# A change to a kernel

A Trainium2 kernel in raw Bass. Each change is traced through the code before it is run; then its result is given, and at the end why.

## The inputs

From the reference program:

~~~python
D_MODEL = 1024
BATCH = 1
SEQ = 1024
DEPTH = 1
DEC_BATCH = 8
DEC_SEQ = 16
PAST_LEN = 512
CHUNK = 64
N_META = 16
EPS = 1e-6
HGRN_HEADS = 4
HGRN_DK = 128
HGRN_DV = 128
HGRN_WIDTH = HGRN_HEADS * HGRN_DK
ATTN_HEADS = 8
KV_HEADS = 2
HEAD_DIM = 64
GQA_GROUP = ATTN_HEADS // KV_HEADS
ATTN_WIDTH = ATTN_HEADS * HEAD_DIM
KV_WIDTH = KV_HEADS * HEAD_DIM
WINDOW = 128
WINDOW_CHUNKS = WINDOW // CHUNK
MIX_WIDTH = HGRN_WIDTH + ATTN_WIDTH
NUM_BUCKETS = 32
MAX_DISTANCE = 128
N_GROUPS = 4
EXPERTS_PER_GROUP = 8
N_EXPERTS = N_GROUPS * EXPERTS_PER_GROUP
TOP_K = 2
D_FF_EXPERT = 512
MOE_BLOCK = 128
SPLITS = (HGRN_WIDTH, 2 * HGRN_WIDTH, 3 * HGRN_WIDTH, 4 * HGRN_WIDTH,
          4 * HGRN_WIDTH + ATTN_WIDTH, 4 * HGRN_WIDTH + ATTN_WIDTH + KV_WIDTH,
          4 * HGRN_WIDTH + ATTN_WIDTH + 2 * KV_WIDTH, 4 * HGRN_WIDTH + ATTN_WIDTH + 2 * KV_WIDTH + D_MODEL)
IN_COLS = 4 * HGRN_WIDTH + ATTN_WIDTH + 2 * KV_WIDTH + 2 * D_MODEL
~~~

The reference program's inputs, by name, type and shape:

~~~text
x_prompt: float32 [1, 1024, 1024]
x_sample: float32 [8, 16, 1024]
cache_swa_k: float32 [1, 8, 128, 2, 64]
cache_swa_v: float32 [1, 8, 128, 2, 64]
state_hgrn: float32 [1, 8, 4, 128, 128]
meta_tokens: float32 [16, 1024]
rel_bias_table: float32 [32, 8]
hgrn_lower_bounds: float32 [2, 512]
w_norm_mix: float32 [1, 1024]
w_in: float32 [1, 1024, 4864]
hgrn_out_norm: float32 [1, 128]
q_norm: float32 [1, 64]
k_norm: float32 [1, 64]
attn_sinks: float32 [1, 8]
w_branch: float32 [1, 1024, 1024]
w_out: float32 [1, 1024, 1024]
w_norm_ffn: float32 [1, 1024]
w_router_group: float32 [1, 1024, 4]
b_router_group: float32 [1, 4]
w_router_expert: float32 [1, 1024, 32]
b_router_expert: float32 [1, 32]
w_expert_gate: float32 [1, 32, 1024, 512]
w_expert_up: float32 [1, 32, 1024, 512]
w_expert_down: float32 [1, 32, 512, 1024]
~~~

## The kernel

This version passes the check below. Parts that the changes do not touch are left out, as marked.

~~~python
from contextlib import ExitStack
import numpy as np
import concourse.bass as bass
from concourse import mybir
F32 = mybir.dt.float32
I32 = mybir.dt.int32
U32 = mybir.dt.uint32
U8 = mybir.dt.uint8
ALU = mybir.AluOpType
ACT = mybir.ActivationFunctionType
AX = mybir.AxisListType.X
ds = bass.ds
P = 128
D = 1024
KC = D // P
SEQ = 1024
PT = SEQ // P
ST = PT
MT = PT + 1
NT = PT + 1
STREAMS, SLEN = 8, 16
META = 16
TOK = SEQ + STREAMS * SLEN + META
H = 4
HW = H * P
AH, KVH, HD = 8, 2, 64
G = AH // KVH
WIN = 128
NE, NG, EPG = 32, 4, 8
# ... lines 30 to 44 left out
UNITS = NE // 4 * 3
# ... lines 46 to 52 left out
def host_constants():
    eye = np.eye(P, dtype=np.float32)
# ... lines 55 to 74 left out
    before = (s < t).astype(np.float32)
    stream_of = (np.arange(P)[:, None] // SLEN == np.arange(STREAMS)[None]).astype(np.float32)
    rows = np.broadcast_to(np.arange(P, dtype=np.float32), (P, P)).copy()
# ... lines 78 to 90 left out
    def sb(self, name, shape, dt=F32):
        return self.ctx.enter_context(self.nc.sbuf_tensor(name, shape, dt))
    def sem(self, name):
        return self.ctx.enter_context(self.nc.semaphore(name))
def project(nc, A, T, ps):
    with ExitStack() as ctx:
# ... lines 97 to 142 left out
        rows = lambda t: META if t == MT else P
        cols = lambda t: (t * P, t * P + rows(t))
# ... lines 145 to 147 left out
        T.used = [s_eye, s_vec, s_keep, s_rstd, s_xs, s_xt, s_xn, s_job, s_exp, s_f, s_kin, s_ln, s_save, s_tb, s_rv, s_vd] + x_in + w_in + s_free
# ... lines 149 to 253 left out
        def _(act):
# ... lines 255 to 279 left out
            for j, (b, kind, a, s) in enumerate(jobs):
# ... lines 281 to 286 left out
                if a == MT and kind in ("hv", "akv"):
                    dst = T.v if kind == "hv" else T.akv
# ... lines 289 to 389 left out
def recur(nc, A, T, ps):
    with ExitStack() as ctx:
# ... lines 392 to 402 left out
        S = m.sb("S", [P, HW])
# ... lines 404 to 425 left out
        s_o = m.sem("r_o")
# ... lines 427 to 439 left out
        sst, qm, vm = by_stream(T.kT), by_stream(T.qT), by_stream(T.bT)
# ... lines 441 to 448 left out
        T.s_states = s_sw
# ... lines 450 to 476 left out
        T.used_r = [s_const, s_eb, s_dl, s_dle, s_qe, s_kc, s_kd, s_kt, s_kdn, s_dd, s_e, s_qk, s_lv, s_m, s_ma, s_o, s_su,
                    s_s, s_sq, s_ss, s_r, s_y, s_yt, s_mx, s_out, s_zw, s_st, s_qm, s_vm, s_so, s_sn, s_sw, s_wgt, s_hg, s_he,
                    s_sg, s_gj, s_ge, s_gs, s_gw, s_aj, s_ac, s_aw] + s_xt
# ... lines 480 to 574 left out
            def tile(i, n):
                if isinstance(i, int) and i == PT - 1:
                    prepare(ST, 0, SLEN)
                else:
                    prepare(i + 1, 1 - n)
                output_gate(i)
# ... lines 581 to 594 left out
        def _(act):
# ... lines 596 to 632 left out
            def queries(i):
                act.wait_ge(s_aj, i + 1)
                if later(i, 1):
                    act.wait_ge(s_aw, 16 * i)
                act.copy(aqs, psa[:, :]).then_inc(s_ac, 1)
# ... lines 638 to 675 left out
            def tile(i, n):
                last = isinstance(i, int) and i == ST
                act.activation(ebl[:, n, :], heads(T.bT[:, i, :])[:, :, P - 1], ACT.Exp)
                for l in range(SLEVELS if last else LEVELS):
                    level(i, l)
                    if l == 0:
                        act.wait_ge(s_kt, i + 2)
                        if later(i, 1):
                            act.wait_ge(s_su, i + 1)
                        act.copy(kdn[:, :], psy[:, :]).then_inc(s_kdn, 1)
                        if later(i, 1):
                            squares(i - 1)
                    if l == 1 and later(i, 1):
                        merge_gate(i - 1, psg)
                    if l == 2 and later(i, 1):
                        scales(i - 1)
                        queries(i - 1)
                    if l == 3 and not last:
                        decays(i + 1, 1 - n)
                    if l == 4 and later(i, 1):
                        mixed(i - 1)
                    if l == 5:
                        output_gate(i)
                if last:
                    mixed(i - 1)
                    act.wait_ge(s_m, i * MD + SLEVELS + 1)
                    diagonal().then_inc(s_ma, 1)
                    queries(i)
                    output_gate(i)
                else:
                    far_levels(i)
# ... lines 707 to 714 left out
        def _(dve):
# ... lines 716 to 764 left out
            def square_sums(i):
                dve.wait_ge(s_sq, i + 1)
                dve.tensor_reduce(ss[:, :], heads(sq[:, :]), AX, ALU.add).then_inc(s_ss, 1)
# ... lines 768 to 786 left out
            def tile(i, n):
                last = isinstance(i, int) and i == ST
                levels = SLEVELS if last else LEVELS
                if last:
                    dve.wait_ge(s_o, PT)
                    dve.memset(near[:, :, :], 0.0)
                    dve.memset(M[:, :], 0.0)
                    dve.drain()
                for l in range(levels):
                    if l + 1 < levels:
                        difference(i, l + 1)
                    operands(i, l)
                    if l == 0 and later(i, 1):
                        dve.wait_ge(s_o, i)
                    if l < MD:
                        near_level(i, l)
                    if l == 1 and later(i, 1):
                        square_sums(i - 1)
                    if l == 2 and later(i, 1):
                        state(i - 1, 1 - n)
                    if l == 3 and later(i, 1):
                        outputs(i - 1)
                if last:
                    near_level(i, levels)
                else:
                    difference(i + 1, 0)
# ... lines 813 to 824 left out
        def _(pe):
# ... lines 826 to 853 left out
            def queries(i, b, k):
                if k == 0:
                    if isinstance(i, int) and i == 0:
                        pe.wait_ge(T.s_waq, 16)
                    if later(i, 1):
                        pe.wait_ge(s_ac, i)
                mm = pe.matmul(psa[:, :], XK(b, k), T.waq[:, k, :], start=(k == 0), stop=(k == KC - 1))
                if k == KC - 1:
                    mm.then_inc(s_aj, 1)
# ... lines 863 to 966 left out
def attend(nc, A, T, ps):
    with ExitStack() as ctx:
        m = Memory(nc, ctx)
        RW = KVH * HD
        SK = WIN + META + SLEN
        far, sink, window, bmeta, qgain, kgain, sfar = T.far, T.sink, T.window, T.bmeta, T.qgain, T.kgain, T.sfar
# ... lines 973 to 980 left out
        kss = m.sb("kss", [P, (MT + 1) * KVH])
        big = m.sb("big", [P, STREAMS * SK])
        kT = m.sb("kTall", [P, TOK])
# ... lines 984 to 990 stand in the diff
        pmT = m.sb("pmT", [P, P])
        one = m.sb("one", [P, KVH])
        mx = m.sb("mx", [P, AH])
        dens = m.sb("dens", [P, 2, AH])
        den = dens[:, 0, :]
        es = m.sb("es", [P, AH])
# ... lines 997 to 1009 left out
        s_p = m.sem("a_p")
# ... lines 1011 to 1014 left out
        s_ma = m.sem("a_ma")
# ... lines 1016 to 1024 stand in the diff
        pairs = lambda ap: ap.rearrange("p (k g) -> p k g", k=KVH)
        ksT = m.sb("ksT", [P, STREAMS, SK])
        wts = big[:, 0:STREAMS * SK].rearrange("p (j n) -> p j n", n=SK)
# ... lines 1028 to 1031 left out
        GJ = 3
        gb = m.sb("gb", [P, GJ, 512])
# ... lines 1034 to 1041 stand in the diff
        s_xt = [m.sem(f"a_xt{n}") for n in range(2)]
        s_gj = m.sem("a_gj")
# ... lines 1044 to 1053 left out
        def _(sp):
            sp.wait_ge(T.s_states, 16 * H)
            with nc.allow_non_contiguous_dma(reason="small tables"):
# ... lines 1057 to 1062 left out
                for cache, out in ((A.cache_swa_k, A.k_sample), (A.cache_swa_v, A.v_sample)):
                    sp.dma_start(out[0, :, 0:WIN - SLEN], cache[0, :, SLEN:WIN]).then_inc(s_out, 16)
                for h in range(AH):
                    rows = slice(h * SLEN, (h + 1) * SLEN)
                    sp.dma_start(sbias[rows, 0:WIN], bass.AP(V.tensor, h * RELS + 127, [[SKEW, SLEN], [1, WIN]])).then_inc(s_sb, 16)
                    sp.dma_start(sbias[rows, WIN + META:SK],
                                 bass.AP(V.tensor, h * RELS + 255, [[SKEW, SLEN], [1, SLEN]])).then_inc(s_sb, 16)
                sp.dma_start(sfar[:, 0:1], bass.AP(V.tensor, 0, [[RELS, AH], [0, SLEN], [1, 1]])).then_inc(s_sb, 16)
# ... lines 1071 to 1077 stand in the diff
                sp.dma_start(T.g_dram[t, :, 0:GJ * 512], gb[:, :, :].rearrange("p j n -> p (j n)")).then_inc(s_gw, 16)
            def load(t, number, buf):
# ... lines 1080 to 1083 left out
            with nc.allow_non_contiguous_dma(reason="small tables"):
                for j in range(STREAMS):
                    sp.dma_start(vmn[META:META + SLEN, j, :],
                                 T.akv[j * SLEN:(j + 1) * SLEN, ST, RW:2 * RW]).then_inc(s_sv, 16)
                    sp.dma_start(vmn[0:META, j, :], T.akv[0:META, MT, RW:2 * RW]).then_inc(s_sv, 16)
                sp.dma_start(A.v_prompt[0, 0].rearrange("w k d -> w (k d)"), T.akv[:, PT - 1, RW:2 * RW]).then_inc(s_out, 16)
                for j in range(STREAMS):
                    sp.dma_start(A.v_sample[0, j, WIN - SLEN:WIN].rearrange("w k d -> w (k d)"),
                                 T.akv[j * SLEN:(j + 1) * SLEN, ST, RW:2 * RW]).then_inc(s_out, 16)
                sp.wait_ge(s_k, 4)
                sp.dma_start(A.k_prompt[0, 0].rearrange("w k d -> w (k d)"), T.akv[:, PT - 1, 0:RW]).then_inc(s_out, 16)
                for j in range(STREAMS):
                    sp.dma_start(A.k_sample[0, j, WIN - SLEN:WIN].rearrange("w k d -> w (k d)"),
                                 T.akv[j * SLEN:(j + 1) * SLEN, ST, 0:RW]).then_inc(s_out, 16)
# ... lines 1098 to 1108 left out
            sp.wait_ge(s_o, PT)
# ... lines 1110 to 1113 left out
        def _(pool):
            w_in = A.w_in[0].rearrange("(k p) n -> p k n", p=P)
            pool.dma_start(wg[2][:, :, :], w_in[:, :, C_GA + 512:C_GA + D]).then_inc(s_wg[2], 16)
            pool.memset(one[:, :], 1.0)
            pool.memset(vm[:, :], 0.0).then_inc(s_z, 1)
            pool.drain()
# ... lines 1120 to 1129 stand in the diff
                                       one[:, :].unsqueeze(2).to_broadcast([P, KVH, META]), ALU.mult).then_inc(s_pm, 1)
            meta(0, first=True)
# ... lines 1132 to 1138 stand in the diff
        @block.scalar
        def _(act):
# ... lines 1141 to 1143 left out
            act.activation(qn[0:META, 0:RW], keys[0:META, MT, :], ACT.Square).then_inc(s_k, 1)
# ... lines 1145 to 1148 left out
            def norm(i):
# ... lines 1150 to 1152 left out
                act.activation(qss[:, :], qss[:, :], ACT.Exp, scale=-0.5).then_inc(s_ql, 1)
            def gate(number, j, bank):
                if j == 0 and (not isinstance(number, int) or number):
                    act.wait_ge(s_gw, 16 * number)
                act.wait_ge(s_gj, GJ * number + j + 1)
                act.activation(gb[:, j, :], ps[2 + bank][:, :], ACT.Exp, scale=-1.0).then_inc(s_ge, 1)
                act.drain()
                act.activation(gb[:, j, :], gb[:, j, :], ACT.Ln, bias=1.0)
                act.drain()
                act.activation(gb[:, j, :], gb[:, j, :], ACT.Exp, scale=-1.0).then_inc(s_gs, 1)
            def operands(i, n, reused=True):
                if reused:
                    act.wait_ge(s_s, (i - 1) * G)
# ... lines 1166 to 1172 left out
            def sample_operands():
                act.wait_ge(s_s, (PT - 1) * G)
                act.wait_ge(s_qt, ST + 1)
                act.copy(qs[:, ST % 2, :].rearrange("p (j g s) -> p g j s", g=G, s=SLEN),
# ... lines 1177 to 1184 stand in the diff
                    for k in range(KVH):
# ... lines 1186 to 1213 stand in the diff
            square(0)
            act.activation(kss[:, 0:NT * KVH], kss[:, 0:NT * KVH], ACT.Ln, scale=1.0 / HD, bias=T.eps[:, :])
            act.activation(kss[0:META, NT * KVH:], kss[0:META, NT * KVH:], ACT.Ln, scale=1.0 / HD, bias=T.eps[0:META, :])
            act.drain()
            act.activation(kss[:, 0:NT * KVH], kss[:, 0:NT * KVH], ACT.Exp, scale=-0.5)
            act.activation(kss[0:META, NT * KVH:], kss[0:META, NT * KVH:], ACT.Exp, scale=-0.5).then_inc(s_k, 1)
# ... lines 1220 to 1222 left out
            for n in range(3):
                act.wait_ge(s_ktp, n + 1)
                w = 512 if n < 2 else P + META
                act.copy(kT[:, 512 * n:512 * n + w], ps[(0, 1, 6)[n]][:, 0:w]).then_inc(s_kte, 1)
            act.drain()
            for n in range(2):
                act.copy(kw[:, n, 0:META], kT[:, SEQ + P:TOK])
            for n in range(2):
                act.wait_ge(s_sk, n + 1)
# ... lines 1232 to 1237 stand in the diff
                tile(2 * i - 1, 1)
                tile(2 * i, 0)
# ... lines 1240 to 1248 left out
            for n in range(2):
                act.copy(ptc[:, 4 * n:4 * n + 4, :], ps[4 + n][:, :].rearrange("p (j n) -> p j n", n=P))
# ... lines 1251 to 1260 stand in the diff
            dve.wait_ge(s_k, 1)
            dve.tensor_reduce(kss[:, 0:NT * KVH], sqk, AX, ALU.add)
            dve.tensor_reduce(kss[0:META, NT * KVH:], qn[0:META, 0:RW].rearrange("p (k n) -> p k n", n=HD), AX, ALU.add)
            dve.drain().then_inc(s_k, 1)
            dve.wait_ge(s_qq, 1)
            dve.tensor_reduce(qss[:, :], qsq.rearrange("p (h n) -> p h n", n=HD), AX, ALU.add).then_inc(s_qr, 1)
# ... lines 1267 to 1284 left out
            def square_sums(i):
                dve.wait_ge(s_qq, i + 1)
                dve.tensor_reduce(qss[:, :], qsq.rearrange("p (h n) -> p h n", n=HD), AX, ALU.add).then_inc(s_qr, 1)
            def queries(i):
                q = T.aq[:, i, :].rearrange("p (k g n) -> p k g n", k=KVH, n=HD)
                qq = qn[:, :].rearrange("p (g k n) -> p k g n", k=KVH, n=HD)
                if not isinstance(i, int) or i:
                    dve.wait_ge(s_qt, i)
                dve.wait_ge(s_ql, i + 1)
                dve.tensor_tensor(qq, q, pairs(qss[:, :]).unsqueeze(3).to_broadcast([P, KVH, G, HD]), ALU.mult)
                dve.drain()
                qh = qn[:, :].rearrange("p (h n) -> p h n", n=HD)
                dve.tensor_tensor(qh, qh, qgain[:, :].unsqueeze(1).to_broadcast([P, AH, HD]), ALU.mult)
                dve.drain().then_inc(s_qn, 1)
            def softmax(i, g, first=False):
                dve.wait_ge(s_s, i * G + g + 1)
                if g >= 2 or not first:
                    dve.wait_ge(s_pt, i * G + g - 1)
                    dve.wait_ge(s_pm, i * G + g - 1)
                for k in range(KVH):
                    h, raw, out = k * G + g, ps[k], sc[:, g % 2, k, :]
                    if first:
                        dve.tensor_tensor(out[:, 0:META], raw[:, 0:META], bmeta[:, h, :], ALU.add)
                        dve.memset(out[:, META:META + P], NEG)
                        dve.tensor_tensor(out[:, META + P:], raw[:, META + P:KEYS], bias[:, h, META + P:], ALU.add)
                    else:
                        dve.tensor_tensor(out, raw[:, 0:KEYS], bias[:, h, :], ALU.add)
                dve.drain()
                mg = pairs(mx[:, :])[:, :, g]
                dve.tensor_reduce(mg, sc[:, g % 2, :, :], AX, ALU.max)
                dve.drain()
# ... lines 1316 to 1346 stand in the diff
                              window[:, :].unsqueeze(1).to_broadcast([P, AH, 2 * P]), ALU.add)
# ... lines 1348 to 1358 stand in the diff
            dve.wait_ge(s_ss, 1)
# ... lines 1360 to 1366 stand in the diff
            dve.drain()
            dve.tensor_scalar(mx[:, :], mx[:, :], sfar[:, 1:2], -1.0, ALU.max, ALU.mult).then_inc(s_ss, 1)
# ... lines 1369 to 1385 left out
            dve.tensor_tensor(T.mg[:, 0:512], T.gt[:, 0, 0, 0, :], T.gt[:, 0, 0, 1, :], ALU.add).then_inc(T.s_mg, 1)
            dve.wait_ge(s_ss, 8)
            for n in range(2):
                for k in range(KVH):
                    rows = slice(64 * k, 64 * k + 64)
                    src = ps[4 + n][rows, :].rearrange("p (j n) -> p j n", n=P)[:, :, 64 * k:64 * k + 64]
                    for c in range(2):
                        dve.tensor_tensor(on2[rows, 4 * n:4 * n + 4, 64 * c:64 * c + 64], src,
                                          den[rows, 4 * n:4 * n + 4].unsqueeze(2).to_broadcast([64, 4, 64]), ALU.mult)
# ... lines 1395 to 1404 stand in the diff
            def scores(i, g, n):
                if g or not isinstance(i, int) or i:
                    pe.wait_ge(s_m, i * G + g)
                if g == 0:
                    pe.wait_ge(s_qs, i + 1)
                for k in range(KVH):
                    rows = slice(64 * k, 64 * k + 64)
# ... lines 1412 to 1414 left out
            def gate(number, n, j, k):
                if k == 0:
                    if j == 0 and (not isinstance(number, int) or number):
                        pe.wait_ge(s_xt[n], 8 * (number - n) + 16 * n)
                    if j >= 2 or not isinstance(number, int) or number:
                        pe.wait_ge(s_ge, GJ * number + j - 1)
                own = isinstance(number, int) and number == 0
                x = xst[:, k // 4, k % 4 * P:(k % 4 + 1) * P] if own else xt[:, n, k * P:(k + 1) * P]
                mm = pe.matmul(ps[2 + (n + j) % 2][:, :], x, wg[j][:, k, :],
                               start=(k == 0), stop=(k == KC - 1))
                if k == KC - 1:
                    mm.then_inc(s_gj, 1)
# ... lines 1427 to 1433 stand in the diff
                        w = sc[:, g % 2, k, :]
                        pe.transpose(ps[4 + k][:, P:2 * P], w[:, META:META + P], T.eye[:, :])
                        last = pe.transpose(ps[4 + k][:, 2 * P:3 * P], w[:, META + P:], T.eye[:, :])
                    last.then_inc(s_pt, 1)
                    if g + 1 < G:
                        scores(i, g + 1, n)
# ... lines 1440 to 1446 stand in the diff
                        if g == G - 1 and f == FILL // 2 - 1:
                            pe.wait_ge(s_pm, i * G + G)
                            pe.wait_ge(s_pa, i * G + G)
                            if not first:
# ... lines 1451 to 1475 stand in the diff
                    gate(0, 0, j, k)
            first_gate(0)
# ... lines 1478 to 1484 left out
            pe.wait_ge(s_sc, 16)
            for j in range(STREAMS):
# ... lines 1487 to 1493 stand in the diff
            first_gate(2)
            tile(0, 0, first=True)
            with pe.Fori(1, PT // 2) as i:
                tile(2 * i - 1, 1)
# ... lines 1498 to 1505 stand in the diff
                    last = pe.matmul(ps[2 * c + g][:, :], T.mixT[:, 0, kk * P:(kk + 1) * P], (T.wb, T.wb1)[c][:, kk, :],
                                     start=(k == 0), stop=(k == H - 1))
                return last
# ... lines 1509 to 1519 stand in the diff
            for j in range(STREAMS):
                last = pe.transpose(ps[4 + j // 4][:, (j % 4) * P:(j % 4 + 1) * P], wts[:, j, 0:WIN], T.eye[:, :])
            last.then_inc(s_ss, 1)
            pe.wait_ge(s_mo, PT)
            for j in range(STREAMS):
                last = pe.transpose(ps[6 + j // 4][0:META + SLEN, (j % 4) * P:(j % 4 + 1) * P],
# ... lines 1526 to 1532 stand in the diff
            for j in range(STREAMS):
                o = ps[4 + j // 4][:, (j % 4) * P:(j % 4 + 1) * P]
                pe.matmul(o, ptc[:, j, :], cv[:, j, :], start=True, stop=False)
# ... lines 1536 to 1542 stand in the diff
def merge(nc, A, T, ps):
    with ExitStack() as ctx:
        m = Memory(nc, ctx)
        at = lambda name, shape, offset, dt=F32: nc.alloc_sbuf_tensor_at(name, shape, dt, offset=offset)
        wb = [T.wb, T.wb1]
# ... lines 1548 to 1550 left out
        mg = T.mg
# ... lines 1552 to 1581 left out
        vm = tiny("o_vm", [P, 8])
# ... lines 1583 to 1630 left out
        def _(sp):
# ... lines 1632 to 1642 left out
            for s in range(STEPS):
                if here(s + 1):
                    gates(s + 1)
                if here(s - 2):
                    sp.wait_ge(s_h, s - 1)
                    dst = A.y_sample.rearrange("b s d -> (b s) d") if s - 2 == ST else A.y_prompt[0, (s - 2) * P:(s - 1) * P, :]
# ... lines 1649 to 1740 left out
        def _(dve):
# ... lines 1742 to 1750 left out
            def half(t, c):
                n = t % 2
                cols = slice(c * 512, c * 512 + 512)
# ... lines 1754 to 1770 left out
            def rows(t):
# ... lines 1772 to 1822 left out
            def residual(t):
                dve.wait_ge(s_po, t + 1)
                dve.wait_ge(s_hr[t % RING], 16 * (t // RING + 1))
                for c in range(2):
                    cols = slice(c * 512, c * 512 + 512)
# ... lines 1828 to 1914 left out
def experts(nc, A, T, ps):
    with ExitStack() as ctx:
# ... lines 1917 to 1953 left out
        shared = lambda g: unit_experts(3 * g)[1]
        @block.sync
        def _(sp):
            def gate(dst, e, sem):
                sp.dma_start(dst[:, :, :], A.w_expert_gate[0, e].rearrange("(p k) f -> p k f", k=KC)).then_inc(sem, 16)
            def up(dst, e, sem):
# ... lines 1960 to 1966 stand in the diff
                if u + 2 < UNITS:
                    sp.wait_ge(s_g, u + 1)
# ... lines 1969 to 2002 left out
        def _(act):
# ... lines 2004 to 2011 left out
            for u in range(UNITS + 1):
                if here(u):
# ... lines 2014 to 2018 left out
                    act.activation(act_[:, :], act_[:, :], ACT.Ln, bias=1.0)
# ... lines 2020 to 2026 stand in the diff
                    act.wait_ge(s_hp, u)
                    if u >= 2:
                        act.wait_ge(s_d, u - 1)
                    act.copy(hT[:, :], ps[6][:, :]).then_inc(s_hc, 1)
                    if j == 2 and u + 1 < UNITS:
                        act.wait_ge(s_u, u + 1)
                        act.dma_start(T.fu[:, :, :], A.w_expert_up[0, shared(g + 1)].rearrange("(p k) f -> p k f", k=KC)).then_inc(T.s_fu, 16)
                    if j == 0 and u < UNITS:
                        act.wait_ge(s_d, u)
                        act.dma_start(T.fd[:, :, :], A.w_expert_down[0, shared(g)].rearrange("(p k) f -> p k f", k=FF // P)).then_inc(T.s_fd, 16)
# ... lines 2037 to 2100 left out
        def _(pe):
# ... lines 2102 to 2114 left out
            for u in range(UNITS + 1):
# ... lines 2116 to 2142 left out
                if here(u - 1):
# ... lines 2144 to 2149 left out
                    for c in range(2):
                        cols = slice(c * 512, c * 512 + 512)
# ... lines 2152 to 2309 left out
        T = Names()
        ps = [ctx.enter_context(nc.psum_tensor(f"ps{i}", [P, 512], F32)) for i in range(8)]
        m = Memory(nc, ctx)
        T.eye = m.sb("eye", [P, P])
        T.eps = m.sb("eps", [P, 1])
        T.s_const = m.sem("s_const")
        T.s_whg = m.sem("whg_in")
        T.s_waq = m.sem("waq_in")
        T.s_aq0 = m.sem("aq0_in")
        T.s_aq = m.sem("aq_in")
        T.wnT = m.sb("wnT", [P, KC])
        T.ones, T.cum = m.sb("ones", [P, P]), m.sb("cum", [P, NE])
        T.slots, T.idx = m.sb("slots", [P, UNITS, 2]), m.sb("idx", [P, UNITS], I32)
        T.n_over, T.over_e, T.over_q = m.sb("n_over", [P, 1], I32), m.sb("over_e", [P, OVER], I32), m.sb("over_q", [P, OVER], I32)
        T.spare = m.sb("spare", [P, 36])
        internal = lambda name, shape: nc.dram_tensor(name, shape, F32, kind="Internal").ap()
        T.xn_dram = internal("xn_dram", [NT, P, D])
        T.g_dram = internal("g_dram", [NT, P, 2 * D])
        T.aq_dram = internal("aq_dram", [NT, P, AH * HD])
        T.x_dram = internal("x_dram", [NT * P, D])
        T.tab = internal("tab", [NT * P * NE, 2])
        at = lambda name, shape, offset, dt=F32: nc.alloc_sbuf_tensor_at(name, shape, dt, offset=offset)
        w_shape, d_shape = [P, KC, FF], [P, FF // P, D]
        T.eg = [at("eg0", w_shape, 149984), at("eg1", w_shape, 18400)]
        T.eu = [at("eu0", w_shape, 166368), at("eu1", w_shape, 34784)]
        T.ed = [at("ed0", d_shape, 117216), at("ed1", d_shape, 51168)]
        T.fg = [at("fg0", w_shape, 84448), at("fg1", w_shape, 133600)]
        T.fu, T.fd = at("fu", w_shape, 100832), at("fd", d_shape, 182752)
        T.s_eg, T.s_eu, T.s_ed = ([m.sem(f"e_{w}{n}") for n in range(2)] for w in ("wg", "wu", "wd"))
        T.s_fg = [m.sem(f"e_fg{n}") for n in range(2)]
        T.s_fu, T.s_fd = m.sem("e_fu"), m.sem("e_fd")
        T.s_slots = m.sem("e_slots")
        T.s_xs = [m.sem(f"e_xs{n}") for n in range(2)]
        T.s_add = m.sem("e_add")
        T.xs = at("xs", [P, 2, D], 199136)
        T.s_wg0 = m.sem("a_wg0")
        T.wg0 = at("wg0", [P, KC, 512], 84448)
        T.wg1 = at("wg1", [P, KC, 512], 212960)
        T.s_wg1 = m.sem("a_wg1")
        T.kgain, T.qgain = at("kgain", [P, HD], 141888), at("qgain", [P, HD], 142144)
        T.sink, T.sfar, T.far = at("sink", [P, AH], 142400), at("sfar", [P, 2], 142432), at("far", [P, AH], 142464)
        T.bmeta, T.window = at("bmeta", [P, AH, META], 142496), at("window", [P, 2 * P], 162368)
        T.s_tab = m.sem("a_tab")
        T.wb1, T.s_wb1 = at("wb1", [P, KC, 512], 84448), m.sem("wb1_in")
        T.wo = [at("wo0", [P, KC, 512], 182752), at("wo1", [P, KC, 512], 212960)]
        T.s_wo = [m.sem(f"m_wo{c}") for c in range(2)]
        T.gt, T.mg = at("gt", [P, 2, 2, 2, 512], 55776), at("mg", [P, D], 199136)
        T.s_gt0, T.s_pb, T.s_mg = m.sem("m_gt0"), m.sem("m_pb"), m.sem("m_mg")
        T.relv_dram = internal("relv_dram", (1, AH * RELS))
        T.V = internal("relv_rows", (P, AH * RELS))
        wide = m.sb("wide", [P, KC * TOK])
        T.xnT = wide[:, :].rearrange("p (k n) -> p k n", k=KC)
        T.mixT = wide[:, 0:NT * 2 * HW].rearrange("p (t n) -> p t n", t=NT)
        with ExitStack() as mix:
            m = Memory(nc, mix)
            T.akv = m.sb("akv", [P, MT + 1, 4 * HD])
# ... lines 2366 to 2381 left out
            T.wb = m.sb("wb", [P, KC, 512])
# ... lines 2383 to 2400 left out
    A = Names()
    A.x_prompt = given("x_prompt")
    A.x_sample = given("x_sample")
    A.cache_swa_k = given("cache_swa_k")
    A.cache_swa_v = given("cache_swa_v")
    A.state_hgrn = given("state_hgrn")
    A.meta_tokens = given("meta_tokens")
    A.rel_bias_table = given("rel_bias_table")
    A.hgrn_lower_bounds = given("hgrn_lower_bounds")
    A.w_norm_mix = given("w_norm_mix")
    A.w_in = given("w_in")
    A.hgrn_out_norm = given("hgrn_out_norm")
    A.q_norm = given("q_norm")
    A.k_norm = given("k_norm")
    A.attn_sinks = given("attn_sinks")
    A.w_branch = given("w_branch")
    A.w_out = given("w_out")
    A.w_norm_ffn = given("w_norm_ffn")
    A.w_router_group = given("w_router_group")
    A.b_router_group = given("b_router_group")
    A.w_router_expert = given("w_router_expert")
    A.b_router_expert = given("b_router_expert")
    A.w_expert_gate = given("w_expert_gate")
    A.w_expert_up = given("w_expert_up")
    A.w_expert_down = given("w_expert_down")
    A.c_eye = given("c_eye")
    A.c_masks = given("c_masks")
    A.c_keep = given("c_keep")
    A.c_bucket = given("c_bucket")
    A.c_window = given("c_window")
    A.c_before = given("c_before")
    A.c_stream = given("c_stream")
    A.c_rows = given("c_rows")
    A.c_tokens = given("c_tokens")
    A.c_group = given("c_group")
    A.c_tab = given("c_tab")
    A.y_prompt = returned("y_prompt")
    A.y_sample = returned("y_sample")
    A.k_prompt = returned("k_prompt")
    A.v_prompt = returned("v_prompt")
    A.s_prompt = returned("s_prompt")
    A.k_sample = returned("k_sample")
# ... lines 2443 to 2447 left out
~~~

## The check

Each version is built for the chip and then run in the instruction-level simulator with its race detector on. The run must end, and the outputs must be finite and agree with the reference within bounds. A version can fail by a data race, a semaphore race, a deadlock, NaN or inf, wrong values, a read of memory that it has not written, or a refusal by the build. The simulator fills memory that was never written with NaN and refuses most reads of bytes that still belong to an earlier tile.

## Change 1, to the kernel above

~~~diff
--- before.py
+++ after.py
@@ -984,7 +984,7 @@
         kw = m.sb("kw", [P, 2, KEYS])
         qs = m.sb("qs", [P, 2, AH * HD])
         qss = m.sb("qss", [P, AH])
-        pt = m.sb("pt", [P, KVH, 2 * P])
+        vm = m.sb("vm", [P, AH * HD])
         m.sb("past_window", [P, 320])
         sc = m.sb("sc", [P, 2, KVH, KEYS])
         pm = m.sb("pm", [P, KVH, G, META])
@@ -1016,9 +1016,9 @@
         s_z = m.sem("a_z")
         s_vm = m.sem("a_vm")
         s_o = m.sem("a_o")
-        s_es = m.sem("a_es")
+        s_nr = m.sem("a_nr")
+        s_vw = m.sem("a_vw")
         s_on = m.sem("a_on")
-        s_ot = m.sem("a_ot")
         s_mo = m.sem("a_mo")
         s_out = m.sem("a_out")
         keys = T.akv[:, :, 0:RW]
@@ -1034,8 +1034,8 @@
         m.sb("past_wg2", [P, 4720])
         wg = [T.wg0, T.wg1, nc.alloc_sbuf_tensor_at("wg2", [P, KC, 512], F32, offset=182752)]
         xt = m.sb("xt", [P, 2, D])
-        vm = m.sb("vm", [P, AH * HD])
-        on = m.sb("on", [P, AH * HD])
+        pt = m.sb("pt", [P, KVH, 2, 2, P])
+        vw = m.sb("vw", [P, 2, RW])
         xst = T.mixT[:, 0:2, HW:]
         qsq = big[:, 0:AH * HD]
         s_wg = [T.s_wg0, T.s_wg1, m.sem("a_wg2")]
@@ -1071,7 +1071,8 @@
                 sp.wait_ge(s_z, 1)
                 for h in range(AH):
                     k = h // G
-                    sp.dma_start(vm[h * META:(h + 1) * META, h * HD:(h + 1) * HD],
+                    c = h % G * P + k * HD
+                    sp.dma_start(vm[h * META:(h + 1) * META, c:c + HD],
                                  T.akv[0:META, MT, RW + k * HD:RW + (k + 1) * HD]).then_inc(s_vm, 16)
             def store(t, number):
                 sp.wait_ge(s_gs, GJ * number + GJ)
@@ -1120,10 +1121,16 @@
             pool.wait_ge(s_b, 16)
             for sem in T.used_r:
                 pool.sem_clear(sem)
-            pool.dma_start(T.wb[:, :, :], A.w_branch[0].rearrange("(k p) n -> p k n", p=P)[:, :, 0:512]).then_inc(T.s_wb, 16)
+            def branch_weights(dst, cols, sem):
+                pool.dma_start(dst[:, 0:H, :], A.w_branch[0, 0:HW].rearrange("(k p) n -> p k n", p=P)[:, :, cols]).then_inc(sem, 16)
+                for k in range(KVH):
+                    first = HW + k * G * HD
+                    pool.dma_start(dst[64 * k:64 * k + 64, H:, :],
+                                   A.w_branch[0, first:first + G * HD].rearrange("(g d) n -> d g n", d=HD)[:, :, cols]).then_inc(sem, 16)
+            branch_weights(T.wb, slice(0, 512), T.s_wb)
             def meta(i, first=False):
                 for g in range(G):
-                    pool.wait_ge(s_p, i * G + g + 1)
+                    pool.wait_ge(s_nr, i * G + g + 1)
                     if g == 0 and not first:
                         pool.wait_ge(s_mt, i)
                     pool.tensor_tensor(pm[:, :, g, :], sc[:, g % 2, :, 0:META],
@@ -1132,7 +1139,7 @@
             with pool.Fori(1, PT) as i:
                 meta(i)
             pool.wait_ge(s_gj, GJ * PT + 1)
-            pool.dma_start(T.wb1[:, :, :], A.w_branch[0].rearrange("(k p) n -> p k n", p=P)[:, :, 512:]).then_inc(T.s_wb1, 16)
+            branch_weights(T.wb1, slice(512, D), T.s_wb1)
             for n, c in enumerate((1, 0)):
                 pool.wait_ge(s_gj, GJ * PT + 2 + n)
                 pool.dma_start(T.wo[c][:, :, :], A.w_out[0].rearrange("(k p) n -> p k n", p=P)[:, :, c * 512:c * 512 + 512]).then_inc(T.s_wo[c], 16)
@@ -1177,8 +1184,8 @@
                          ps[7][:, :].rearrange("p (g j s) -> p g j s", g=G, s=SLEN))
                 act.drain().then_inc(s_qs, 1)
             def finish(i):
-                act.wait_ge(s_ot, i + 1)
-                act.copy(T.mixT[:, i, HW:], ps[7][:, :]).then_inc(s_mo, 1)
+                act.wait_ge(s_o, i + 1)
+                act.copy(T.mixT[:, i, HW:], ps[6][:, :]).then_inc(s_mo, 1)
             def tile(i, n, first=False, last=False):
                 for g in range(G):
                     act.wait_ge(s_m, i * G + g + 1)
@@ -1186,28 +1193,31 @@
                         h = k * G + g
                         act.activation(sc[:, g % 2, k, :], sc[:, g % 2, k, :], ACT.Exp, bias=mx[:, h:h + 1],
                                        accum_out=dens[:, n, h:h + 1])
+                    eg = pairs(es[:, :])[:, :, g]
+                    act.activation(eg, eg, ACT.Exp)
                     act.drain().then_inc(s_p, 1)
                     if g == 1:
                         norm(i + 1)
+                    elif g == 3:
+                        gate(i + 1, 1, n)
                     act.wait_ge(s_pt, i * G + g + 1)
                     for k in range(KVH):
-                        act.copy(pt[:, k, :], ps[4 + k][:, P:3 * P])
+                        act.copy(pt[:, k, :, g % 2, :], ps[4 + k][:, P:3 * P].rearrange("p (b q) -> p b q", q=P))
                     act.drain().then_inc(s_pa, 1)
                     if g == 0:
+                        if not first:
+                            finish(i - 1)
+                            act.copy(vw[:, n, :], T.akv[:, i, RW:2 * RW]).then_inc(s_vw, 1)
                         square(i + 1)
                         gate(i, 2, n)
                     elif g == 1:
-                        if not first:
-                            finish(i - 1)
                         gate(i + 1, 0, 1 - n)
                     elif g == 2:
                         if last:
                             sample_operands()
                         else:
                             operands(i + 1, 1 - n, not first)
-                        gate(i + 1, 1, n)
                     else:
-                        act.activation(es[:, :], es[:, :], ACT.Exp).then_inc(s_es, 1)
                         act.wait_ge(s_mt, i + 1)
                         act.copy(pmT[:, :], ps[4][:, 0:P]).then_inc(s_ma, 1)
             act.wait_ge(s_k, 2)
@@ -1232,6 +1242,7 @@
                 act.copy(ksT[:, 4 * n:4 * n + 4, 0:WIN], ps[4 + n][:, :].rearrange("p (j n) -> p j n", n=P))
             act.copy(ksT[:, :, WIN:WIN + META], kT[:, SEQ + P:TOK].unsqueeze(1).to_broadcast([P, STREAMS, META]))
             act.copy(ksT[:, :, WIN + META:], kT[:, SEQ:SEQ + P].rearrange("p (j s) -> p j s", s=SLEN)).then_inc(s_sk, 1)
+            act.copy(vw[:, 0, :], T.akv[:, 0, RW:2 * RW])
             operands(0, 0, reused=False)
             tile(0, 0, first=True)
             with act.Fori(1, PT // 2) as i:
@@ -1251,10 +1262,10 @@
             act.drain().then_inc(s_ss, 1)
             act.wait_ge(s_ss, 9)
             for n in range(2):
-                for odd in range(2):
-                    rows = slice(64 * odd, 64 * odd + 64)
-                    act.copy(T.mixT[rows, ST, HW:].rearrange("p (c j s) -> p c j s", c=4, s=SLEN)[:, :, 4 * n:4 * n + 4, :],
-                             ps[6 + n][rows, :].rearrange("p (j c o s) -> p o c j s", j=4, c=4, o=2)[:, odd])
+                for k in range(KVH):
+                    rows = slice(64 * k, 64 * k + 64)
+                    act.copy(T.mixT[rows, ST, HW:].rearrange("p (g j s) -> p g j s", g=G, s=SLEN)[:, :, 4 * n:4 * n + 4, :],
+                             ps[6 + n][rows, :].rearrange("p (j k g s) -> p k g j s", j=4, k=KVH, g=G)[:, k])
         @block.vector
         def _(dve):
             sqk = big[:, 0:NT * RW].rearrange("p (t k n) -> p (t k) n", k=KVH, n=HD)
@@ -1316,31 +1327,28 @@
                 dve.tensor_tensor(mg, mg, pairs(sink[:, :])[:, :, g], ALU.max)
                 dve.drain()
                 dve.tensor_scalar(mg, mg, -1.0, None, ALU.mult)
-                if g == G - 1:
-                    dve.drain()
-                    dve.tensor_tensor(es[:, :], sink[:, :], mx[:, :], ALU.add)
+                dve.drain()
+                dve.tensor_tensor(pairs(es[:, :])[:, :, g], pairs(sink[:, :])[:, :, g], mg, ALU.add)
                 dve.drain().then_inc(s_m, 1)
-            def finish(i, n, first=False):
-                d = dens[:, n, :]
-                dve.wait_ge(s_es, i + 1)
-                dve.tensor_tensor(d, d, es[:, :], ALU.add)
+            def normalize(i, g, n):
+                d = pairs(dens[:, n, :])[:, :, g]
+                dve.wait_ge(s_p, i * G + g + 1)
+                dve.tensor_tensor(d, d, pairs(es[:, :])[:, :, g], ALU.add)
                 dve.drain()
                 dve.reciprocal(d, d)
                 dve.drain()
-                dve.wait_ge(s_o, i + 1)
-                if not first:
-                    dve.wait_ge(s_ot, i)
-                dve.tensor_tensor(on[:, :].rearrange("p (h n) -> p h n", n=HD), ps[6][:, :].rearrange("p (h n) -> p h n", n=HD),
-                                  d.unsqueeze(2).to_broadcast([P, AH, HD]), ALU.mult).then_inc(s_on, 1)
-            def tile(i, n, first=False, second=False):
-                softmax(i, 0, first)
-                if not first:
-                    finish(i - 1, 1 - n, second)
-                softmax(i, 1, first)
-                square_sums(i + 1)
-                softmax(i, 2, first)
-                queries(i + 1)
-                softmax(i, 3, first)
+                for k in range(KVH):
+                    w = sc[:, g % 2, k, :]
+                    dve.tensor_scalar(w, w, dens[:, n, k * G + g:k * G + g + 1], None, ALU.mult)
+                dve.drain().then_inc(s_nr, 1)
+            def tile(i, n, first=False):
+                for g in range(G):
+                    softmax(i, g, first)
+                    if g == 1:
+                        square_sums(i + 1)
+                    elif g == 2:
+                        queries(i + 1)
+                    normalize(i, g, n)
             queries(0)
             dve.wait_ge(s_b, 16)
             dve.tensor_tensor(bias[:, :, META:], bias[:, :, META:],
@@ -1348,11 +1356,10 @@
             dve.tensor_copy(bias[:, :, 0:META], far[:, :].unsqueeze(2).to_broadcast([P, AH, META]))
             dve.drain()
             tile(0, 0, first=True)
-            tile(1, 1, second=True)
+            tile(1, 1)
             with dve.Fori(1, PT // 2) as i:
                 tile(2 * i, 0)
                 tile(2 * i + 1, 1)
-            finish(PT - 1, 1)
             dve.wait_ge(s_sb, 16 * (2 * AH + 1))
             dve.tensor_copy(sbias[:, WIN:WIN + META], sfar[:, 0:1].to_broadcast([P, META]))
             dve.drain()
@@ -1360,7 +1367,7 @@
             for n in range(3):
                 js = slice(3 * n, min(3 * n + 3, STREAMS))
                 w = js.stop - js.start
-                dve.tensor_tensor(wts[:, js, :], ps[4 + n][:, 0:w * SK].rearrange("p (j n) -> p j n", n=SK),
+                dve.tensor_tensor(wts[:, js, :], ps[(4, 5, 7)[n]][:, 0:w * SK].rearrange("p (j n) -> p j n", n=SK),
                                   sbias[:, :].unsqueeze(1).to_broadcast([P, w, SK]), ALU.add)
             dve.drain()
             dve.tensor_reduce(mx[:, :], wts, AX, ALU.max)
@@ -1395,10 +1402,8 @@
             dve.drain().then_inc(s_on, 1)
         @block.tensor
         def _(pe):
-            def queries(i, reused=True):
+            def queries(i):
                 pe.wait_ge(s_qn, i + 1)
-                if reused:
-                    pe.wait_ge(s_mo, i - 1)
                 for g in range(G):
                     last = pe.transpose(ps[7][:, g * P:(g + 1) * P], qn[:, g * P:(g + 1) * P], T.eye[:, :])
                 last.then_inc(s_qt, 1)
@@ -1427,7 +1432,7 @@
             FILL = GJ * KC // G
             def tile(i, n, first=False, last_=False):
                 for g in range(G):
-                    pe.wait_ge(s_p, i * G + g + 1)
+                    pe.wait_ge(s_nr, i * G + g + 1)
                     if g or not first:
                         pe.wait_ge(s_pa, i * G + g)
                     for k in range(KVH):
@@ -1440,7 +1445,7 @@
                     elif not last_:
                         scores(i + 1, 0, 1 - n)
                     if g == 2:
-                        queries(i + 1, not first)
+                        queries(i + 1)
                     for f in range(FILL):
                         j, k = divmod(g * FILL + f, KC)
                         gate(i + 1, 1 - n, j, k)
@@ -1451,25 +1456,22 @@
                                 pe.wait_ge(s_ma, i)
                             pe.transpose(ps[4][:, 0:P], pm[:, :, :, :].rearrange("p k g m -> p (k g m)"),
                                          T.eye[:, :]).then_inc(s_mt, 1)
-                    if g == 0 and not first:
-                        pe.wait_ge(s_on, i)
-                        normalized()
+                    if g % 2 == 0:
+                        continue
+                    if g == 1 and not first:
+                        pe.wait_ge(s_vw, i)
                     pe.wait_ge(s_pa, i * G + g + 1)
-                    for k in range(KVH):
-                        h = k * G + g
-                        o = ps[6][:, h * HD:(h + 1) * HD]
-                        c = slice(RW + k * HD, RW + (k + 1) * HD)
-                        if not first:
-                            pe.matmul(o, pt[:, k, 0:P], T.akv[:, i - 1, c], start=(h == 0), stop=False)
-                        pe.matmul(o, pt[:, k, P:], T.akv[:, i, c], start=(first and h == 0), stop=False)
+                    two = slice(2 * P * (g // 2), 2 * P * (g // 2 + 1))
+                    for b in range(1 if first else 0, 2):
+                        for k in range(KVH):
+                            pe.matmul(ps[6][64 * k:64 * k + 64, two], vw[:, n if b else 1 - n, k * HD:(k + 1) * HD],
+                                      pt[:, k, b, :, :], start=(g == 1 and (first or b == 0)), stop=False)
                 pe.wait_ge(s_ma, i + 1)
                 if first:
                     pe.wait_ge(s_vm, 16 * AH)
-                pe.matmul(ps[6][:, :], pmT[:, :], vm[:, :], start=False, stop=True).then_inc(s_o, 1)
-            def normalized():
-                for c in range(4):
-                    last = pe.transpose(ps[7][:, c * P:(c + 1) * P], on[:, c * P:(c + 1) * P], T.eye[:, :])
-                last.then_inc(s_ot, 1)
+                for c in range(G):
+                    last = pe.matmul(ps[6][:, c * P:(c + 1) * P], vm[:, c * P:(c + 1) * P], pmT[:, :], start=False, stop=(c == G - 1))
+                last.then_inc(s_o, 1)
             def first_gate(j):
                 pe.wait_ge(s_wg[j], 16)
                 for k in range(KC):
@@ -1487,7 +1489,7 @@
                 last = pe.transpose(ps[4 + j // 4][:, (j % 4) * P:(j % 4 + 1) * P], ck[:, j, :], T.eye[:, :])
                 if j % 4 == 3:
                     last.then_inc(s_sk, 1)
-            queries(0, reused=False)
+            queries(0)
             pe.wait_ge(s_kte, 3)
             pe.wait_ge(s_sk, 3)
             scores(0, 0, 0)
@@ -1498,8 +1500,6 @@
                 tile(2 * i, 0)
             tile(PT - 1, 1, last_=True)
             pe.wait_ge(s_qs, ST + 1)
-            pe.wait_ge(s_on, PT)
-            normalized()
             def branch(c, g):
                 for k in range(H):
                     kk = g * H + k
@@ -1509,11 +1509,11 @@
             for j in range(STREAMS):
                 for k in range(KVH):
                     rows = slice(64 * k, 64 * k + 64)
-                    last = pe.matmul(ps[4 + j // 3][rows, (j % 3) * SK:(j % 3 + 1) * SK],
+                    last = pe.matmul(ps[(4, 5, 7)[j // 3]][rows, (j % 3) * SK:(j % 3 + 1) * SK],
                                      qs[rows, ST % 2, j * G * SLEN:(j + 1) * G * SLEN],
                                      ksT[rows, j, :], start=True, stop=True)
             last.then_inc(s_ss, 1)
-            pe.wait_ge(T.s_wb, 16)
+            pe.wait_ge(T.s_wb, 48)
             branch(0, 0)
             branch(0, 1).then_inc(T.s_pb, 1)
             pe.wait_ge(s_ss, 3)
@@ -1526,7 +1526,7 @@
                                     wts[:, j, WIN:SK], T.eye[:, :])
             last.then_inc(s_ss, 1)
             pe.wait_ge(s_ge, GJ * NT)
-            pe.wait_ge(T.s_wb1, 16)
+            pe.wait_ge(T.s_wb1, 48)
             branch(1, 0)
             pe.wait_ge(s_ss, 7)
             pe.wait_ge(s_sv, 16 * 2 * STREAMS + 16)
@@ -1536,7 +1536,7 @@
                 last = pe.matmul(o, ptm[:, j, :], vmn[:, j, :], start=False, stop=True)
             last.then_inc(s_ss, 1)
             branch(1, 1).then_inc(T.s_pb, 1)
-            pe.wait_ge(s_on, PT + 1)
+            pe.wait_ge(s_on, 1)
             for j in range(STREAMS):
                 last = pe.transpose(ps[6 + j // 4][:, (j % 4) * P:(j % 4 + 1) * P], on2[:, j, :], T.eye[:, :])
             last.then_inc(s_ss, 1)
@@ -1960,7 +1960,6 @@
                 sp.dma_start(dst[:, :, :], A.w_expert_up[0, e].rearrange("(p k) f -> p k f", k=KC)).then_inc(sem, 16)
             def down(dst, e, sem):
                 sp.dma_start(dst[:, :, :], A.w_expert_down[0, e].rearrange("(p k) f -> p k f", k=FF // P)).then_inc(sem, 16)
-            gate(T.fg[1], shared(1), T.s_fg[1])
             sp.dma_start(ids[:, :], A.c_rows).then_inc(s_ids, 16)
             for u in range(UNITS):
                 g, j, n = u // 3, u % 3, u % 2
@@ -2020,7 +2019,7 @@
                     act.drain()
                     act.activation(act_[:, :], act_[:, :], ACT.Exp, scale=-1.0).then_inc(s_sg, 1)
                 g, j = u // 3, u % 3
-                if j == 1 and g >= 1 and 3 * g + 3 < UNITS:
+                if j == 1 and 3 * g + 3 < UNITS:
                     e = shared(g + 1)
                     act.dma_start(T.fg[(g + 1) % 2][:, :, :], A.w_expert_gate[0, e].rearrange("(p k) f -> p k f", k=KC)).then_inc(T.s_fg[(g + 1) % 2], 16)
                 if here(u - 1):
~~~

### Trace

1. The diff, hunk by hunk.
- `pt` (512 words) gives its place to `vm` (512 words).
- `s_es`, `s_ot` go; `s_nr`, `s_vw` come.
- After `xt`, `vm` and `on` give way to `pt [P,KVH,2,2,P]` and `vw [P,2,RW]`.
- SP: `vm` columns become `h % G * P + k * HD`.
- Pool: branch weights in three DMAs each; `meta` waits on `s_nr`.
- ACT: `finish` reads `ps[6]`; `tile` exponentiates `es` per g, fills `pt` slot `g % 2` and `vw`, moves a gate; the sample copy is reordered.
- DVE: `normalize` per g replaces `finish`; sample scores come from banks 4, 5, 7.
- PE: transposed output product in `ps[6]`; `normalized` goes; waits become 48 and `s_on` 1.
- Experts: the initial `fg[1]` load moves from SP to ACT at u=1.

2. Space. Removed after `xt`: 2048+2048 bytes. Added: `pt` 4096, `vw` 1024. Growth is 1024. If `xt` starts where `wg2` ends, 182752+16384=199136, then +8192=207328, +4096=211424, +1024=212448, below `wg1` at 212960. The padding's own start is in left-out lines, but it exists to clear `wg2`, so the sum is plausible, with 512 bytes to spare. `vm` has the old `pt` size, so `past_window` does not move.

3. Does `pool.memset(vm...)` at the start now hit bytes still in use? The old `pt` was first written in tile 0; `vm` is written at once, while SP alone waits `T.s_states, 16 * H`. `past_window` must cover 162368..163392 with 1280 bytes, so `vm` lies at about 160064..162368. Whether the state stores of `recur` read from there depends on left-out allocations. Undecided; it remains a risk.

4. Layout of the new product. Output rows `64 * k : 64 * k + 64` are head dims. At g=1 `two` is 0:256 and `pt` slots 0,1 hold g=0,1; at g=3 `two` is 256:512 and the slots hold g=2,3. So `ps[6][64k+d, g*128+q]` is head k*4+g. `branch_weights` puts `w_branch[HW + k*256 + g*64 + d]` at row 64k+d, block H+g: the same head and dim. `vm` puts head h at rows h*16 and columns g*128+k*64; with `pmT` rows ordered (k g m), each block c sums only g=c. All consistent.

5. Written bits. For i>0, g=1, b=0, start is true once for rows 0..63 and once for 64..127. The Trainium skill's PSUM page says this clears the whole bank on the written quadrants. The two k outputs lie in different quadrants, so neither clears the other. b=1 accumulates. At g=3 the columns 256:512 have clear bits: b=0 overwrites, b=1 adds. Tile 0 has only b=1 with start true at g=1, then an overwrite at g=3. The meta matmuls add to all four blocks. Only c=3 has stop; that page says the last flag has no effect.

6. Can PE overwrite `ps[6]` before ACT has read it? In tile i, ACT at g=0 runs `finish(i - 1)` after `s_o` ≥ i, then copies `vw` and increments `s_vw`. PE at g=1 waits `s_vw, i`. At i=1 that is 1 after one increment; at i=7, 7 after seven. ACT is a strict FIFO, so the later copy's completion covers `finish`. For the sample part, bank 6 is written only after `pe.wait_ge(s_mo, PT)`. Closed.

7. `vw` slots. Tile 0 reads slot 0, written before `operands(0, 0)` and covered by ACT drains before `s_pa` ≥ 2. Tile 1 reads 1 and 0. Tile 2 rewrites slot 0 after `s_o` ≥ 2, when tile 1's reads are over. Closed.

8. `pt` slots. ACT at g=2 rewrites slot 0 after `s_pt` ≥ i*4+3, whose transpose PE issues after the g=1 matmuls; matmuls complete in program order. The next tile's g=0 waits for a transpose after the g=3 product. Closed.

9. Softmax chain for (i,g). DVE writes `sc`, `mx`, `es`, drains, `s_m`. ACT does both exponentials, drains, `s_p`. DVE adds, drains, reciprocates, drains, scales `sc`, drains, `s_nr`. PE and Pool wait on `s_nr`. The buffer is reused at g+2 after `s_pt` and `s_pm`. `es` is sink minus max, so the denominator includes the sink. Scalar and data are both SBUF, legal on DVE.

10. Deadlock in a middle tile? `square_sums(i + 1)` needs ACT's g=0 square, whose `finish` needs only the previous `s_o`. ACT's `norm(i + 1)` at g=1 follows its `s_p`, and DVE supplies `s_qr` before `normalize(i, 1)`. `queries(i + 1)` on DVE needs that norm and precedes `normalize(i, 2)`, which PE at g=2 needs. No cycle. The moved `gate(i+1, 1, n)`: PE ends j=1 at index 15, in g=2, so ACT at g=3 can proceed. PE's j=2 starts at index 16 and needs `s_ge` ≥ 3(i+1)+1, met by ACT's g=1 gate. The next tile's j=0 needs 3(i+1)+2, met at g=3. Closed.

11. Removed wait `s_mo, i - 1` in PE `queries`. It guarded the old output transposes in `ps[7]`. What remains is ACT `operands(i)` reading `ps[7]`; `scores(i, 0)` already waited `s_qs, i + 1` before `queries(i + 1)`. Sample scores enter bank 7 after `pe.wait_ge(s_qs, ST + 1)`. Closed.

12. Sample part. Banks 4, 5, 7 agree on PE and DVE, three streams each, 480 columns. Bank 4's `pmT` read is covered by `s_ma` ≥ 8. The later bank 7 write follows `s_ss` ≥ 3 and hence DVE's read. The copy takes partition 64k+d and columns (j k g s) at k; `on2` holds the value in both 64-column halves, so c=k exists. Destination (g j s) matches step 4. `s_on` now has one increment, wait 1.

13. Weights: three DMAs of 16 give 48, both waits read 48, the full total. `wb1` overlays `wg0`, still after `s_gj` ≥ 25. Shapes [128,4,512] and [64,4,512] match with contiguous last dims.

14. Experts: at u=1, g=0, ACT loads `shared(1)` into `fg[1]` with the same semaphore and a total of one first load. Group 1 starts at u=3, so it comes in time. Closed.

15. Build: the moving operand `pt[:, k, b, :, :]` is [P,2,128] against an output of [64,256]. The counts agree at 256 and the run is contiguous. The Trainium skill does not say whether the builder wants equal ranks; a small risk.

16. Weighing: no certain fault. Open are the early `vm` memset at its new place, the 512-byte margin and the operand rank. The riskiest visible access is the overwrite of `ps[6]` at g=1, closed by `pe.wait_ge(s_vw, i)`. The forecast is a pass.

Verdict before the run: it passes the check (chance of passing: 77 in 100).

### Result

The version passed the check. It also gave the right result on a Trainium2 chip.

## Why change 1 passed

A near version failed with a data race:

~~~text
PsumBankConflict: PSUM bank conflict (core 0): PE WRITE(ps6) and the earlier Activation READ(ps6) both use PSUM bank 6, partitions 0-31, and nothing orders them: the earlier instruction is Activation instruction #849 and engine PE is only synchronized with Activation instructions through #845.
Prior Instruction I-4471 : ACT TensorCopy wait:S[a_o]>=8 out=[dt.float32@wide_set+7680:[[9344, 128], [1, 512]]] in=[dt.float32@ps6_set:[[512, 128], [1, 512]]]  update:S[a_mo]++1
[cut]
~~~

From that version to this one:

~~~diff
--- before.py
+++ after.py
@@ -1368,5 +1368,5 @@
                 js = slice(3 * n, min(3 * n + 3, STREAMS))
                 w = js.stop - js.start
-                dve.tensor_tensor(wts[:, js, :], ps[4 + n][:, 0:w * SK].rearrange("p (j n) -> p j n", n=SK),
+                dve.tensor_tensor(wts[:, js, :], ps[(4, 5, 7)[n]][:, 0:w * SK].rearrange("p (j n) -> p j n", n=SK),
                                   sbias[:, :].unsqueeze(1).to_broadcast([P, w, SK]), ALU.add)
             dve.drain()
@@ -1510,5 +1510,5 @@
                 for k in range(KVH):
                     rows = slice(64 * k, 64 * k + 64)
-                    last = pe.matmul(ps[4 + j // 3][rows, (j % 3) * SK:(j % 3 + 1) * SK],
+                    last = pe.matmul(ps[(4, 5, 7)[j // 3]][rows, (j % 3) * SK:(j % 3 + 1) * SK],
                                      qs[rows, ST % 2, j * G * SLEN:(j + 1) * G * SLEN],
                                      ksT[rows, j, :], start=True, stop=True)
~~~

The easiest break was the reuse of output bank 6 when the sample scores begin. ACT's last `finish` waits `s_o` at 8, then copies `ps[6]` into `T.mixT` and increments `s_mo`. Before the score matmuls PE has waited for `s_qs` at `ST + 1` and, in the last tile, `s_ma` at 8. Neither covers that copy.

This version puts streams 6 and 7 in bank 7 through `ps[(4, 5, 7)[j // 3]]`. The last ACT read there is in `sample_operands`, whose `act.drain().then_inc(s_qs, 1)` meets PE's wait. Bank 6 is next written after `pe.wait_ge(s_mo, PT)`. DVE reads the same three banks.

The near version used `ps[4 + j // 3]`, so streams 6 and 7 went to bank 6. Its message names an ACT copy out of `ps6` with `wait:S[a_o]>=8` and `S[a_mo]++1`, writing at offset 7680 = 7 × 1024 + 512, tile 7's attention half. PE was synchronized only through ACT #845, and the copy is #849. The PE instruction is not named; likely it is the stream 6 matmul.

The old kernel could use bank 6 because DVE read it and PE waited `s_on` at `PT` first. The rule, from the message and the PSUM page: accesses by two engines to one bank and quadrant need an order.

The trace in hindsight. The forecast was right. Steps 6 and 11 decided it: bank 6 is held back by `pe.wait_ge(s_mo, PT)`, bank 7 by `pe.wait_ge(s_qs, ST + 1)`.

Step 12 is false in "three streams each, 480 columns": banks 4 and 5 hold three streams and 480 columns, but bank 7 holds streams 6 and 7, 2 × 160 = 320 columns.

Steps 2 and 3 rested partly on left-out allocations. The pass settles the early `vm` memset for the simulator, the space margin and the operand rank of step 15; the chip run gave right results but does not prove the memset ordered. Step 16 ranked the `ps[6]` overwrite at g=1 as riskiest; the near version shows the handover to the sample scores was as exposed.

To carry over. When a change moves the reader of a PSUM bank from one engine to another and drops the old wait, check each later writer of that bank, including the code after the loop, for a wait that covers the new reader's last copy.
